# A change to a kernel

A Trainium2 kernel in raw Bass. Each change is traced through the code before it is run; then its result is given, and at the end why.

## The inputs

From the reference program:

~~~python
D_MODEL = 1024
BATCH = 1
SEQ = 1024
DEPTH = 1
DEC_BATCH = 8
DEC_SEQ = 1
PAST_LEN = 2048
PAGE_SIZE = 128
H_A = 8
HD_A = 64
D_A = H_A * HD_A
D_LORA_W = 64
D_LORA_A = 64
D_LORA_G = 128
GN_EPS = 64e-5
H_Q = 8
H_KV = 2
G_Q = H_Q // H_KV
HD_B = 64
D_B = H_Q * HD_B
WINDOW = 128
ATTN_BLOCK = 128
N_KEYS = 128
N_EXPERTS = N_KEYS * N_KEYS
PEER_HEADS = 8
PEER_DKEY = 256
PEER_HALF = PEER_DKEY // 2
PEER_TOPK = 16
PEER_BLOCK = 128
OFF_R = 0
OFF_K = OFF_R + D_A
OFF_V = OFF_K + D_A
OFF_WD = OFF_V + D_A
OFF_AD = OFF_WD + D_LORA_W
OFF_GD = OFF_AD + D_LORA_A
SHIFT_W = OFF_GD + D_LORA_G
OFF_Q = SHIFT_W
OFF_KB = OFF_Q + D_B
OFF_VB = OFF_KB + H_KV * HD_B
OFF_GA = OFF_VB + H_KV * HD_B
OFF_GB = OFF_GA + D_MODEL
D_IN = OFF_GB + D_MODEL
N_MOD = 6
LN_EPS = 1e-5
DEEPNORM_ALPHA = (2.0 * DEPTH) ** 0.25
DEEPNORM_BETA = (8.0 * DEPTH) ** -0.25
NEG_INF = -1e30
kernel_name = 'rwkv7_swa_sink_peer_deepnorm_step'
~~~

The reference program's inputs, by name, type and shape:

~~~text
x_prompt: float32 [1, 1024, 1024]
x_sample: float32 [8, 1, 1024]
state_wkv: float32 [1, 8, 8, 64, 64]
state_shift: float32 [1, 8, 1792]
cache_k_win: float32 [1, 8, 128, 2, 64]
cache_v_win: float32 [1, 8, 128, 2, 64]
c_prompt: float32 [1, 1024]
c_sample: float32 [8, 1024]
ln_in_g: float32 [1024]
ln_in_b: float32 [1024]
w_ada: float32 [1, 1024, 6144]
b_ada: float32 [1, 6144]
w_in: float32 [1, 1024, 4608]
mu_shift: float32 [1, 1792]
rwkv_w0: float32 [1, 512]
rwkv_w2: float32 [1, 64, 512]
rwkv_a0: float32 [1, 512]
rwkv_a2: float32 [1, 64, 512]
rwkv_g2: float32 [1, 128, 512]
rwkv_k_k: float32 [1, 512]
rwkv_k_a: float32 [1, 512]
rwkv_r_k: float32 [1, 8, 64]
rwkv_gn_g: float32 [1, 512]
rwkv_gn_b: float32 [1, 512]
attn_sinks: float32 [1, 8]
w_pa: float32 [1, 512, 1024]
w_pb: float32 [1, 512, 1024]
w_o: float32 [1, 1024, 1024]
ln1_g: float32 [1, 1024]
ln1_b: float32 [1, 1024]
peer_wq: float32 [1, 1024, 2048]
peer_sub_keys: float32 [1, 2, 128, 128]
peer_u: float32 [1, 16384, 1024]
peer_v: float32 [1, 16384, 1024]
ln2_g: float32 [1, 1024]
ln2_b: float32 [1, 1024]
~~~

## The kernel

This version passes the check below. Parts that the changes do not touch are left out, as marked.

~~~python
from contextlib import ExitStack
import concourse.bass as bass
from concourse import mybir
F32 = mybir.dt.float32
F32R = mybir.dt.float32r
BF16 = mybir.dt.bfloat16
U32 = mybir.dt.uint32
ALU = mybir.AluOpType
ACT = mybir.ActivationFunctionType
AX_X = mybir.AxisListType.X
P = 128
D = 1024
KD = D // P
TP = 1024
NS = 8
# ... lines 16 to 21 left out
C = 64
# ... lines 23 to 27 left out
WIN = 128
NB = TP // WIN
NEG = -1e30
NH = 8
TOPK = 16
NKEY = 128
SCALE = HD ** -0.5
CONST = {}
VEC = {}
def _layout(table, names):
    at = 0
    for name, n in names:
        table[name] = (at, n)
# ... lines 41 to 50 stand in the diff
SH_M, SC_M, GT_M, SH_F, SC_F, GT_F = (8 * i for i in range(6))
def carry(eng, sem):
    eng.sem_inc(sem, 1)
# ... lines 54 to 68 left out
        self.tag, self.at, self.ns, self.before = tag, at, ns, before
# ... lines 70 to 79 left out
def kernel_program(nc, io):
    with ExitStack() as top:
        def sb(stack, name, shape, dt=F32):
            return stack.enter_context(nc.sbuf_tensor(name, shape, dt))
        def pb(stack, name, shape, dt=F32):
            return stack.enter_context(nc.psum_tensor(name, shape, dt))
# ... lines 86 to 91 left out
            return sems
        def sems(stack, *names):
            out = [nc.alloc_semaphore(n) for n in names]
# ... lines 95 to 107 stand in the diff
        for s, n in enumerate(("dh", "dl")):
            env[n] = nc.alloc_sbuf_tensor_at(n, [P, KD, TDN], F32R, offset=dense_at + s * 4 * KD * TDN)
        env["hf"] = nc.alloc_sbuf_tensor_at("hf_b", [P, KD, TDN], F32, offset=dense_at + 4 * KD * TDN)
        env["keys_at"] = nc.sbuf_base
        env["keys"] = sb(top, "keys", [P, 2, P])
        env["qt"] = sb(top, "qt", [P, NH, P])
        env["keys_loaded"], env["q_loaded"] = sems(top, "keys_loaded", "q_loaded")
        env["beside"] = Beside(None, io, {})
        with ExitStack() as first:
            ha = sb(first, "ha", [P, KD, TS])
            env["c"] = sb(first, "c", [P, KD, 1 + NS])
            x = sb(first, "x", [P, KD, T])
            x_at = nc.sbuf_base - 4 * KD * T
# ... lines 121 to 136 left out
            env["early"] = Early(nc, sb, sems, first, PART_A)
            attention(**env, part=PART_A, x_at=x_at)
            output_and_queries(**env, ha=ha, x_at=x_at)
        with ExitStack() as rest:
            sparse = env["sparse"] = Sparse(nc, io, sb, sems, rest, consts)
            env["feed"] = Feed(BESIDE_INTERVAL)
            env["select"] = Select(nc, sb, pb, sems, rest, consts, sparse, env["keys"], env["qt"], env["keys_loaded"], env["q_loaded"])
# ... lines 144 to 146 left out
            with ExitStack() as second:
# ... lines 148 to 158 left out
                    rwkv_inputs(**env, part=PART_B, h=hb, w=w, w_loaded=w_loaded, x_stored=None)
                    rwkv_scan(**env, part=PART_B, h=hb)
                    rwkv_samples(**env, part=PART_B)
# ... lines 162 to 168 stand in the diff
            peer_down(**env)
W_IN_AT = 217056
class Early:
# ... lines 172 to 184 left out
    at, n = CONST[name]
    return consts[:, at:at + n]
def vec(vecs, name, k=None):
    at, n = VEC[name]
# ... lines 189 to 192 left out
class Ada:
    def __init__(self, nc, sb, pb, sems, ph, consts, vecs, mod, c, slabs, first, count, tag):
        self.nc, self.consts, self.vecs, self.mod, self.c = nc, consts, vecs, mod, c
        self.slabs, self.slots, self.first, self.count = slabs, len(slabs), first, count
        self.row = sb(ph, f"row_{tag}", [P, 2, ADA])
# ... lines 198 to 200 left out
        self.cleared, self.summed, self.row_ready, self.turned, self.biased = sems(
# ... lines 202 to 207 left out
    def clear(self, dve):
        self.nc.vector.memset(self.row_ps[:], 0.0).then_inc(self.cleared, 1)
    def product(self, pe, n):
        pe.wait_ge(self.loaded[n % self.slots], 16 * (n // self.slots + 1))
        if n == 0:
            pe.wait_ge(self.cleared, 1)
# ... lines 214 to 228 left out
    def rows(self, act, n):
# ... lines 230 to 232 left out
        self.nc.scalar.activation(self.row[:, n % 2], self.row_ps[:], ACT.Copy).then_inc(self.row_ready, 1)
    def bias(self, dve, scale_at):
        V = self.nc.vector
        at, size = 2 * self.first, 2 * self.count
# ... lines 237 to 330 left out
class Norm:
    def __init__(self, nc, sb, pb, sm, ph, consts, vecs, x, name):
        self.nc, self.consts, self.vecs, self.x, self.name = nc, consts, vecs, x, name
        self.mean = sb(ph, f"mean_{name}", [P, NT, TN])
# ... lines 335 to 344 left out
    def sums(self, out, src):
        for k in range(KD):
            mm = self.nc.tensor.matmul(out[:, 0:TN], col(self.consts, "mean"), src[:, k], start=k == 0, stop=k == KD - 1)
        return mm
    def sum_mean(self, pe, t):
        if t >= 2:
            pe.wait_ge(self.mean_ready, t)
        self.sums(self.mean_ps[t % 2], self.tile(t)).then_inc(self.mean_summed, 1)
# ... lines 353 to 394 left out
        at = slice(TP // 2, TP // 2 + NS)
# ... lines 396 to 399 left out
def rwkv_inputs(nc, io, sb, pb, sems, consts, vecs, part, h, ya, ob, kt, kh, bh, vt, sgd, pc, w, w_loaded, x_stored, last, edge, beside,
# ... lines 401 to 425 left out
    with ExitStack() as ph:
        tag = part.tag
        w_small = sb(ph, f"w_small_{tag}", [P, NP, P])
        before = sb(ph, "before", [P, 14, NS]) if part.ns else None
# ... lines 430 to 435 left out
        ps = [pb(ph, f"ps{s}_{tag}", [P, part.nt, 512]) for s in range(2)]
# ... lines 437 to 663 left out
        self.nc, self.io, self.part, self.h = nc, io, part, h
        self.w = sb(ph, "w_side", [P, 2, KD, P])
        self.out = sb(ph, "side_out", [P, 2, part.nt, part.tn])
        self.ps = pb(ph, "side_ps", [P, 512])
# ... lines 668 to 694 left out
        for at in products:
# ... lines 696 to 712 left out
def rwkv_scan(nc, io, sb, pb, sm, consts, part, h, ya, kt, kh, bh, vt, pc, state, beside, **_):
    NL = len(LEVELS)
    with ExitStack() as ph:
        tag = part.tag
        room = sb(ph, f"scan_room_{tag}", [P, SCAN_ROOM])
        at = [0]
        def rows(*shape):
# ... lines 720 to 734 left out
        level = rows(NL, NP, C)
# ... lines 736 to 936 left out
                        V.scalar_tensor_tensor(inv[slot][:, q], inv[slot][:, q], -1.0, mask("ident64"), ALU.mult, ALU.add)\
# ... lines 938 to 993 left out
def rwkv_samples(nc, io, sb, pb, sems, consts, vecs, mod, part, c, ya, ob, kt, kh, bh, vt, sgd, beside, ws=None, x_at=None, **_):
    tag, TPH = part.tag, part.tp
    with ExitStack() as ph:
        if part.ns:
# ... lines 998 to 1003 left out
            WAYS = ((part1, 0), (part2, NP), (part1, 2 * NP))
# ... lines 1005 to 1021 left out
        def samples(t):
# ... lines 1023 to 1031 left out
        with nc.Block(no_gpsimd_drain=True) as block:
# ... lines 1033 to 1049 left out
            def _(pe):
                M = nc.tensor.matmul
                def sample_sums(way, p):
                    src, first = WAYS[way]
# ... lines 1054 to 1231 left out
def attention(nc, io, sb, pb, sm, sems, consts, part, ob, early, beside, x_at=None, **_):
    tag, tp, t_all = part.tag, part.tp, part.t
    with ExitStack() as at:
# ... lines 1235 to 1242 left out
        with ExitStack() as ph:
# ... lines 1244 to 1264 left out
            with nc.Block(no_gpsimd_drain=True) as block:
# ... lines 1266 to 1307 left out
                def _(pe):
# ... lines 1309 to 1314 left out
                            mm = nc.tensor.transpose(pt_ps[:, n, 0], vx[:, b * P:(b + 1) * P], col(consts, "ident"))
# ... lines 1316 to 1326 left out
                    def values(b):
                        slot = b % 2
                        pe.wait_ge(exped, b * 9 + 8)
                        for half in range(2):
                            if b or half:
                                pe.wait_ge(p_taken, b * 2 + half)
                            else:
                                pe.wait_ge(v_taken, len(rounds))
                            for c in range(4):
                                for q in range(2):
                                    mm = nc.tensor.transpose(pt_ps[:, c, q], prob[slot][:, 4 * half + c, q * WIN:(q + 1) * WIN],
                                                             col(consts, "ident"))
                            mm.then_inc(p_turned, 1)
                        pe.wait_ge(p_taken, b * 2 + 2)
                        if b:
                            pe.wait_ge(o_taken, b)
                        for kv in range(2):
                            for c in range(NP):
                                for q in range(2):
                                    mm = nc.tensor.matmul(o_ps[:, kv, c], prob_t[:, 4 * kv + c, q],
                                                          vtok[:, b + q, kv * HD:(kv + 1) * HD], start=q == 0, stop=q == 1)
                        mm.then_inc(o_summed, 1)
                        pe.wait_ge(o_ready, b + 1)
                        for c in range(NP):
                            mm = nc.tensor.transpose(ot_ps[:, c], o[:, c].rearrange("p a b -> p (a b)"), col(consts, "ident"))
                        mm.then_inc(o_turned, 1)
# ... lines 1353 to 1356 left out
                        beside.tensor(pe, "values", b)
# ... lines 1358 to 1360 left out
                def _(act):
# ... lines 1362 to 1373 left out
                    def values(b):
                        for half in range(2):
                            act.wait_ge(p_turned, b * 2 + half + 1)
                            if b and half == 0:
                                act.wait_ge(o_summed, b)
                            S.activation(prob_t[:, 4 * half:4 * half + 4], pt_ps[:], ACT.Copy).then_inc(p_taken, 1)
                        if b + 1 < NB:
                            exp(b + 1)
                        act.wait_ge(o_turned, b + 1)
                        S.activation(ob[:, :, b * WIN:(b + 1) * WIN], ot_ps, ACT.Copy).then_inc(o_taken, 1)
# ... lines 1384 to 1426 left out
def sample_attention(nc, io, sb, pb, sm, consts, q_all, k_new, v_new, kc, vc, rel, loaded, ob, tp):
    with ExitStack() as ph:
# ... lines 1429 to 1434 left out
        row = sb(ph, "self_row", [1, 64])
        ones = sb(ph, "ones_row", [1, P])
# ... lines 1437 to 1468 left out
                nc.tensor.transpose(v_ps[:], v_new, col(consts, "ident")).then_inc(pe_step, 1)
                pe.wait_ge(dve_step, 5)
                pe.wait_ge(act_step, 2)
                nc.tensor.transpose(s_ps[:, 0:WIN], s_t[:].rearrange(flat), col(consts, "ident"))
# ... lines 1473 to 1475 left out
                nc.tensor.transpose(pt_ps[:], s[:, 0:WIN], col(consts, "ident")[0:64, 0:64]).then_inc(pe_step, 1)
                nc.tensor.transpose(row_ps[:], s[:, WIN:], col(consts, "ident")[0:64, 0:64]).then_inc(pe_step, 1)
# ... lines 1478 to 1529 left out
def merge_stage(nc, io, sb, pb, sems, ph, part, ya, ob, mh, ml, early, x, x_back, beside):
    SETS = 3
    tag, nt, tn = part.tag, part.nt, part.tn
    ORDER = [(m, t) for m in range(KD) for t in range(nt)]
    half = sb(ph, f"merge_half_{tag}", [P, 2, 2, tn])
    whole = half[:, :, 0]
    ps = [[pb(ph, f"merge_ps{s}{q}_{tag}", [P, 512]) for q in range(2)] for s in range(SETS)]
# ... lines 1537 to 1609 left out
TSP = 512
TDN = TP - TSP
TS = TSP + NS
SAMPLES = TSP // P
# ... lines 1614 to 1620 left out
class Output:
    def __init__(self, nc, io, sb, pb, sems, ph, consts, vecs, mod, part, x, mh, ml, hf, raw, o_loaded, at=None):
        self.nc, self.io, self.consts, self.vecs, self.mod, self.part = nc, io, consts, vecs, mod, part
# ... lines 1624 to 1631 left out
        self.size = part.t // 2
        self.extra = sb(ph, f"sample_part_{tag}", [P, KD, NS])
        self.ps = [pb(ph, f"wo_ps{s}_{tag}", [P, nt, 512]) for s in range(2)]
# ... lines 1635 to 1682 left out
    def mean(self, pe, j):
# ... lines 1684 to 1689 left out
            mm = self.nc.tensor.matmul(self.mean_ps[:, 0:self.size], col(self.consts, "mean"), self.tile(j)[:, k], start=k == 0, stop=k == KD - 1)
# ... lines 1691 to 1703 left out
            mm = self.nc.tensor.matmul(self.var_ps[:, 0:self.size], col(self.consts, "mean"), self.square(j)[:, k], start=k == 0, stop=k == KD - 1)
# ... lines 1705 to 1720 left out
        at = j * self.size
# ... lines 1722 to 1727 left out
        at = self.part.at + j * self.size
        sp.wait_ge(self.scaled, (j + 1) * KD)
        sp.dma_start(self.io["x_saved"][:, :, at:at + self.size], self.tile(j)).then_inc(self.x_stored, 16)
def output_and_queries(nc, io, sb, pb, sems, consts, vecs, mod, ha, x_at, ya, ob, mix_at, early, keys, qt, keys_loaded, q_loaded, beside, **_):
# ... lines 1732 to 1735 left out
    with ExitStack() as ph:
        x = nc.alloc_sbuf_tensor_at("x_a", [P, KD, TS], F32, offset=x_at)
        raw, rows = (nc.alloc_sbuf_tensor_at(n, [P, 2, KD, P], F32, offset=x_at + 4 * KD * TS + q * 8 * KD * P)
# ... lines 1739 to 1758 left out
        with nc.Block() as block:
            @block.sync
            def _(sp):
# ... lines 1762 to 1765 left out
                def store_rows(i):
                    at, size = members(i)
# ... lines 1768 to 1796 left out
            def _(pe):
                def turn(i):
                    at, size = members(i)
# ... lines 1800 to 1806 left out
                            mm = nc.tensor.transpose(row_ps[f][0:size, k], hf[:, f * HALF + k, at:at + size], col(consts, "ident"))
# ... lines 1808 to 1837 left out
            def _(act):
# ... lines 1839 to 1844 left out
                def turned_rows(i):
                    _, size = members(i)
# ... lines 1847 to 1904 left out
def output_dense(nc, io, sb, pb, sems, consts, vecs, mod, ya, ob, mix_at, early, dh, dl, hf, beside, **_):
    part = PART_B
    HALF = KD // 2
    with ExitStack() as ph:
# ... lines 1909 to 1917 left out
        with nc.Block(no_gpsimd_drain=True) as block:
# ... lines 1919 to 1942 left out
            def _(act):
# ... lines 1944 to 1956 left out
                for f in range(2):
                    k = slice(f * HALF, (f + 1) * HALF)
                    act.wait_ge(o.modulated, 2 * KD)
                    nc.scalar.activation(dh[:, k], hf[:, k], ACT.Copy).then_inc(d_high, 1)
# ... lines 1961 to 1985 left out
RU, RV = 4, 8
GRP = 4
# ... lines 1988 to 1993 stand in the diff
        self.idx_u = sb(ph, "idx_u", [P, SAMPLES, P], U32)
        self.idx_v = sb(ph, "idx_v", [P, SAMPLES, P], U32)
        self.idx_sm = sb(ph, "idx_sm", [P, NS], U32)
        self.gate = sb(ph, "pick_gate", [P, SAMPLES, P])
        self.gate_sm = sb(ph, "gate_sm", [P, NS])
        self.dots = sb(ph, "dots", [P, 2, P])
# ... lines 2000 to 2006 stand in the diff
        self.v_landed = sems(ph, *(f"v{s}_landed" for s in range(RV)))
        (self.cleared, self.idx_ready, self.turned_ready, self.xt_loaded, self.dotted, self.gelu_done, self.weighed,
         self.w_turned, self.diag_ready, self.v_used, self.ff_taken, self.ff_stored, self.carried) = sems(
            ph, "diag_cleared", "idx_ready", "idx_v_ready", "xt_loaded", "dotted", "pick_gelu", "pick_weighed",
            "pick_turned", "diag_ready", "v_used", "ff_taken", "ff_stored", "sparse_carried")
    def early_rows(self, sb, ph):
# ... lines 2013 to 2023 stand in the diff
            V.memset(t[:], 0.0).then_inc(self.cleared, 1)
    def load_rows(self, sp, i):
        if i >= 2:
            sp.wait_ge(self.dotted, i * P)
        sp.dma_start(self.rows(i), self.io["h_rows"][i * P:(i + 1) * P]).then_inc(self.xt_loaded, 16)
    def gather_u(self, pool, n):
# ... lines 2030 to 2038 left out
        else:
# ... lines 2040 to 2044 left out
            if t == 0:
                pool.wait_ge(self.turned_ready, SAMPLES + 1)
# ... lines 2047 to 2049 left out
    def gather_v(self, pool, n):
        if n >= RV:
            pool.wait_ge(self.v_used, (n - RV) // GRP + 1)
# ... lines 2053 to 2056 left out
        self.nc.gpsimd.indirect_dma_start(self.v[:, n % RV], None, self.io["v"],
                                          bass.IndirectOffsetOnAxis(ap=index, axis=0)).then_inc(self.v_landed[n % RV], 16)
# ... lines 2059 to 2064 left out
    def dot(self, dve, n):
# ... lines 2066 to 2079 left out
        V.tensor_tensor_reduce(self.u[:, n % RU], self.u[:, n % RU], self.rows(i), 1.0, 0.0, ALU.mult, ALU.add,
                               accum_out=self.dots[:, i % 2, k:k + 1]).then_inc(self.dotted, 1)
    def gelu(self, act, i):
        if i == SAMPLES:
            act.wait_ge(self.dotted, U_SAMPLES + 2 * NS)
            self.nc.scalar.activation(self.weight_sm[:], self.dots_sm[:], ACT.Gelu).then_inc(self.gelu_done, 1)
# ... lines 2086 to 2088 left out
            act.wait_ge(self.w_turned, i - 1)
        self.nc.scalar.activation(self.weight[:, i % 2], self.dots[:, i % 2], ACT.Gelu).then_inc(self.gelu_done, 1)
    def weigh(self, dve, i):
# ... lines 2092 to 2100 stand in the diff
        pe.wait_ge(self.weighed, i + 1)
        self.nc.tensor.transpose(ps, self.weight[:, i % 2], col(self.consts, "ident")).then_inc(self.w_turned, 1)
    def spread(self, act, i, ps, taken):
        act.wait_ge(self.w_turned, i + 1)
# ... lines 2105 to 2112 stand in the diff
        n = g * GRP
        samples = n >= V_SAMPLES
        i = n // P
        first, last = (g % 8 == 0, g % 8 == 7) if not samples else (n == V_SAMPLES, n > V_SAMPLES)
        for m in range(n, n + GRP):
            pe.wait_ge(self.v_landed[m % RV], 16 * (m // RV + 1))
        if g == 0:
            pe.wait_ge(self.cleared, 3)
        if samples:
            pe.wait_ge(self.weighed, SAMPLES + 1)
        elif g % (P // GRP) == 0:
            pe.wait_ge(self.diag_ready, i + 1)
        if first and g:
            pe.wait_ge(self.ff_taken, g // 8)
        carry(pe, self.carried)
# ... lines 2128 to 2148 stand in the diff
        self.samples = sparse and i == SAMPLES
        self.at = i * P if sparse else TS + i * P
        self.n = NS if self.samples else P
# ... lines 2152 to 2159 left out
NGRP = P // GRP
# ... lines 2161 to 2180 left out
        for step in range(STEPS):
# ... lines 2182 to 2190 left out
class Feed:
# ... lines 2192 to 2201 left out
        self.step = 0
# ... lines 2203 to 2205 left out
        self.values = False
# ... lines 2207 to 2300 left out
    def weights(self, now, out, turn=True):
        cost = self.flush(now, out)
        for i, (what, at) in list(self.stage.items()):
            if at <= now and ("weigh", i) not in [e for _, _, e in self.later]:
                if i == SAMPLES:
                    self.weighted[i] = now
                    self.stage.pop(i)
                elif turn and self.gv * GRP >= i * P:
                    out.append(("turn_weights", i))
                    self.weighted[i] = now + 3.0
                    self.stage.pop(i)
        return cost
# ... lines 2313 to 2344 left out
def plan_beside(feed):
    beats = {}
    now = 0.0
    first = [("rows", 0), ("rows", 1), ("scores", 0, 0), ("scores", 0, 1), ("scores", 0, 2), ("scores", 0, 3)]
    for cut, gap, room in cuts():
        out = beats[cut] = first
        first = []
# ... lines 2352 to 2372 left out
        self.select, self.io, self.beats = select, io, beats
# ... lines 2374 to 2390 left out
    feed.interval, feed.values = UP_INTERVAL, True
# ... lines 2392 to 2444 left out
        self.top = -(-nc.sbuf_base // 32) * 32
        g1 = place("g_back1", [P, TDN // GS, GLOAD, GS], F32, offset=self.top)
        self.size = (self.top - nc.sbuf_base) // 4 + TDN * GLOAD
# ... lines 2448 to 2461 left out
class Select:
    FREE = 4 * (2 * NJ * NKEY + 3 * NJ * TOPK + NH * NSUM + 2 * NH * TOPK + 8 * NH * TOPK + NH * TOPK)
    def __init__(self, nc, sb, pb, sems, ph, consts, sparse, keys, qt, keys_loaded, q_loaded):
        self.nc, self.consts, self.sparse = nc, consts, sparse
        self.keys, self.qt, self.keys_loaded, self.q_loaded = keys, qt, keys_loaded, q_loaded
        at = nc.sbuf_base
        sb(ph, "align", [P, (-(at // 4)) % 8 + 8])
        self.at = nc.sbuf_base
        assert self.at % 32 == 0
        self.s_in = sb(ph, "scores", [P, NJ, NKEY])
        self.s2 = sb(ph, "rest", [P, NJ, NKEY])
# ... lines 2473 to 2477 left out
        self.top = sb(ph, "top", [P, NH, TOPK])
# ... lines 2479 to 2506 left out
    def on_sync(self, sp, io, e):
        if e[0] == "query":
            _, m, half = e
# ... lines 2510 to 2524 left out
    def on_tensor(self, pe, e):
        nc = self.nc
        ident = col(self.consts, "ident")
# ... lines 2528 to 2557 left out
        S = self.nc.scalar
# ... lines 2559 to 2591 left out
    def steps(self, kind):
# ... lines 2593 to 2597 left out
        iota = col(self.consts, "iota16")[0:n].unsqueeze(1).unsqueeze(1).to_broadcast(wide)
# ... lines 2599 to 2631 left out
        for a0, a1, nb, at in ((0, AFIRST, TOPK, 0), (AFIRST, TOPK, AFIRST, EARLY)):
# ... lines 2633 to 2719 left out
def peer_up(nc, io, sb, pb, sems, consts, dh, dl, sparse, feed, ahead, start, select, **_):
    order = plan_up(feed)
    select.count(order)
    with ExitStack() as ph:
# ... lines 2724 to 2727 left out
        ps = [pb(ph, f"hid_ps{s}", [P, TDN]) for s in range(2)]
        slots = sb(ph, "slots", [P, 2, 3, P])
        first = sb(ph, "first", [P, 2, GRP, NKEY])
# ... lines 2731 to 2739 left out
        with nc.Block(no_gpsimd_drain=True) as block:
            @block.sync
            def _(sp):
# ... lines 2743 to 2754 left out
                for e in order:
# ... lines 2756 to 2773 left out
                    elif e[0] == "query":
                        _, m, half = e
# ... lines 2776 to 2796 left out
            def _(pe):
                pe.wait_ge(select.keys_loaded, 16)
                for e in order:
# ... lines 2800 to 2810 left out
                    elif e[0] == "sum_gates":
                        g = e[1]
                        pe.wait_ge(first_ready, GRP * (g + 1))
# ... lines 2814 to 2823 left out
            def _(act):
                S = nc.scalar
                for e in order:
                    if e[0] == "split_u":
# ... lines 2828 to 2831 left out
                        S.activation(uh[:, b % RING], raw[:, b % 2], ACT.Copy).then_inc(u_high, 1)
                    elif e[0] == "finish_u":
# ... lines 2834 to 2837 left out
                        S.activation(hid[:, b % 2], ps[b % 2][:], ACT.Copy if b < NQ else ACT.Gelu).then_inc(finished, 1)
# ... lines 2839 to 2852 left out
                    elif e[0] == "take_gates":
# ... lines 2854 to 2858 left out
                        S.activation(gates[:, b % 2, :, g % GB * GRP:(g % GB + 1) * GRP],
                                     g_ps[g % 2][:].rearrange("p t k -> p k t"), ACT.Copy).then_inc(g_taken, 1)
# ... lines 2861 to 2863 left out
            def _(dve):
                V = nc.vector
                sparse.clear(dve)
                for e in order:
                    if e[0] == "gates":
# ... lines 2869 to 2875 left out
                        iota = col(consts, "iota")
# ... lines 2877 to 2880 left out
                        V.tensor_tensor(second[:, g % 2], iota.unsqueeze(1).to_broadcast([P, GRP, NKEY]),
                                        slots[:, d % 2, 1, at:at + GRP].unsqueeze(2).to_broadcast([P, GRP, NKEY]),
# ... lines 2883 to 2888 left out
                        V.tensor_tensor(ul[:, b % RING], raw[:, b % 2], uh[:, b % RING].bitcast(F32), ALU.subtract)\
                            .then_inc(u_low, 1)
                    else:
# ... lines 2892 to 2899 stand in the diff
ON_DVE = 5
def plan_down(feed):
# ... lines 2902 to 2909 left out
    def ends(turn):
        nonlocal folded
        while folded <= SAMPLES and feed.step >= (folded * NSTEP + NSTEP if folded < SAMPLES else SAMPLES * NSTEP + 1):
            later.append((now + 6.0, ("back", folded)))
            later.append((now + 13.0, ("fold", folded, 0)))
            later.append((now + 15.0, ("fold", folded, 1)))
            folded += 1
            if folded > SAMPLES:
                later.append((now + 16.0, ("load_dense",)))
                at = now + 18.0
                for group in ((0, 1), (2,)):
                    for stage in range(5):
                        for t in group:
                            later.append((at, ("end", t, stage)))
                            at += 2.5
                later.append((at, ("alpha",)))
        while later and later[0][0] <= now and (turn or later[0][1][0] != "fold"):
            out.append(later.pop(0)[1])
    def sparse_work(turn):
        nonlocal now
        ends(turn)
        while True:
            feed.issue(now, out)
            feed.weights(now, out, turn)
            now += feed.groups(now, out) * 0.95
            if not feed.dots(now, out):
# ... lines 2936 to 2943 stand in the diff
            if p + 1 < PAIRS and q in (2, 5):
                c = (p + 1) * GR + q // 4
                out += [("low_v", c), ("low_w", c)]
# ... lines 2947 to 2957 stand in the diff
    out += [("join", m) for m in BLOCKS]
    for stage in range(5):
        out += [("end", t, stage) for t in (3, 4)]
    return out
def peer_down(nc, io, sb, pb, sems, consts, vecs, mod, dh, dl, sparse, feed, ahead, start, select, keys_at, **_):
    order = plan_down(feed)
    fills = {}
    for e in order:
        if e[0] in ("turn_weights", "fold") or (e[0] == "piece" and e[3] >= KEPT):
            fills[e[:3]] = len(fills)
    with ExitStack() as ph:
        sb(ph, "value_room", [P, ahead.size])
# ... lines 2970 to 2977 left out
        rows = start.raw
# ... lines 2979 to 2983 left out
        kept_ps = [pb(ph, f"kept_ps{m}", [P, TDN]) for m in range(KEPT)]
        turn_ps = select.flat_ps
        (v_high, v_low, weighted, w_high, w_low, summed, taken, cleared, kept, last_summed,
         xs_loaded, xd_loaded, r0, r1, ff_turned, ff_scaled, ff_added, dense_scaled, joined, ln_mean, ln_centred, ln_squared, ln_var,
         ln_root, ln_inverted, ln_multiplied, ln_scaled, ln_scaled_act, y_stored) = sems(
# ... lines 2989 to 2991 left out
            "ln_mean", "ln_centred", "ln_squared", "ln_var", "ln_root", "ln_inverted", "ln_multiplied", "ln_scaled", "ln_scaled_act",
            "y_stored")
        v_loaded, h_loaded, g_loaded, r_loaded = ahead.v_loaded, ahead.h_loaded, ahead.g_loaded, (r0, r1)
        def members(i):
            return (i * P, P) if i < SAMPLES else (TSP, NS)
        def end_tile(t):
            which, at, n, _ = ENDS[t]
# ... lines 2999 to 3005 stand in the diff
                for e in order:
                    if e == ("load_v", 2):
# ... lines 3008 to 3021 left out
                    elif e[0] == "rows":
                        sparse.load_rows(sp, e[1])
                    elif e[0] == "take":
                        sparse.store(sp, e[1])
# ... lines 3026 to 3032 stand in the diff
                            .then_inc(r_loaded[i % 2], 16)
                    elif e[0] == "load_dense":
                        sp.wait_ge(sparse.v_used, (V_SAMPLES + NS) // GRP)
                        sp.dma_start(xd, io["x_saved"][:, :, TS:T]).then_inc(xd_loaded, 16)
                    elif e[0] == "end" and e[2] == 4:
                        t = e[1]
                        _, _, n, at = ENDS[t]
# ... lines 3040 to 3046 stand in the diff
                for e in order:
                    if e[0] == "gather_u":
# ... lines 3049 to 3052 left out
            def _(act):
                S = nc.scalar
                for e in order:
                    if e[0] == "split_v":
# ... lines 3057 to 3061 left out
                        S.activation(vh[:, s, r], v_raw[:, c % 2], ACT.Copy).then_inc(v_high, 1)
                    elif e[0] == "weigh_v":
# ... lines 3064 to 3068 left out
                        S.activation(wh[:, s, r], prod[:, c % 2], ACT.Copy).then_inc(w_high, 1)
# ... lines 3070 to 3075 left out
                    elif e[0] == "alpha":
                        act.wait_ge(xd_loaded, 16)
                        for m in BLOCKS:
                            S.activation(xd[:, m], xd[:, m], ACT.Copy, scale=ALPHA).then_inc(dense_scaled, 1)
                    elif e[0] == "end" and e[2] == 2:
                        t = e[1]
                        act.wait_ge(ln_centred, t + 1)
                        act.wait_ge(sparse.v_used, (V_SAMPLES + NS) // GRP)
# ... lines 3084 to 3086 left out
                    elif e[0] == "end" and e[2] == 3:
# ... lines 3088 to 3091 left out
                        S.activation(rstd[:, t % 2, 0:ENDS[t][2]], end_ps(t, 1), ACT.Sqrt, bias=col(consts, "ln_eps")).then_inc(ln_root, 1)
# ... lines 3093 to 3100 left out
            def _(pe):
                for e in order:
                    if e[0] == "piece":
# ... lines 3104 to 3110 left out
                        ps = turn_ps if whole else kept_ps[m]
# ... lines 3112 to 3124 left out
                    elif e[0] == "fold":
# ... lines 3126 to 3130 left out
                        for k in range(HALF):
                            mm = nc.tensor.transpose(turn_ps[:, k * P:k * P + n], rows[0:n, i % 2, f * HALF + k],
                                                     col(consts, "ident")[0:n, 0:n])
                        mm.then_inc(ff_turned, 1)
                    elif e[0] == "end" and e[2] in (0, 3):
                        t = e[1]
                        if e[2] == 0:
                            pe.wait_ge(sparse.ff_taken, SAMPLES * NSTEP + 1)
                            if t < SPARSE_ENDS:
                                pe.wait_ge(ff_added, 2 * (SAMPLES + 1))
                            else:
                                pe.wait_ge(joined, KD)
                            if t >= 2:
                                pe.wait_ge(ln_root, t - 1)
                            src, half, done = end_tile(t), 0, ln_mean
                        else:
                            pe.wait_ge(ln_squared, t + 1)
                            src, half, done = square[:, t % 2, :, 0:ENDS[t][2]], 1, ln_var
                        for k in range(KD):
                            mm = nc.tensor.matmul(end_ps(t, half), col(consts, "mean"), src[:, k], start=k == 0, stop=k == KD - 1)
# ... lines 3151 to 3158 left out
            def _(dve):
                V = nc.vector
                for m in range(KD - KEPT):
                    V.memset(acc[:, m], 0.0).then_inc(cleared, 1)
                sums = kept_joined = 0
                for e in order:
# ... lines 3165 to 3187 left out
                        V.tensor_tensor(wl[:, s, r], prod[:, c % 2], wh[:, s, r].bitcast(F32), ALU.subtract)\
                            .then_inc(w_low, 1)
                    elif e[0] == "add":
# ... lines 3191 to 3199 stand in the diff
                    elif e[0] == "weigh":
                        sparse.weigh(dve, e[1])
                    elif e[0] == "fold":
# ... lines 3203 to 3206 left out
                        gate = mod[:, g_at, 0:1].to_broadcast([P, HALF, n]) if i < SAMPLES else mod[:, g_at, 1:]
# ... lines 3208 to 3217 left out
                    elif e[0] == "join":
# ... lines 3219 to 3221 left out
                        else:
# ... lines 3223 to 3226 left out
                            else:
                                dve.wait_ge(kept, PAIRS)
# ... lines 3229 to 3236 left out
                    elif e[0] == "end" and e[2] == 4:
# ... lines 3238 to 3240 left out
                        dve.wait_ge(ln_root, t + 1)
# ... lines 3242 to 3254 left out
        at, n = CONST[name]
# ... lines 3256 to 3259 left out
    put("ident64", np.tile(i64, (2, 1)))
# ... lines 3261 to 3270 left out
    put("iota", np.tile(np.arange(P), (P, 1)))
    put("iota16", np.tile(np.arange(16), (P, 1)))
# ... lines 3273 to 3277 left out
def _host_inputs(v):
# ... lines 3279 to 3289 left out
    first = v["x_prompt"][0, 0:TSP]
# ... lines 3291 to 3298 left out
        at, n = VEC[name]
# ... lines 3300 to 3320 left out
    rows = np.arange(P)[:, None] % 32
# ... lines 3322 to 3335 left out
    first = np.where(np.arange(2 * WIN) < WIN, NEG, b)
# ... lines 3337 to 3348 left out
def kernel(**inputs):
# ... lines 3350 to 3354 left out
    io = {n: nc.dram_tensor("in_" + n, a.shape, mybir.dt.from_np(a.dtype), kind="ExternalInput").ap()
          for n, a in arrays.items()}
# ... lines 3357 to 3359 left out
    io["ff_rows"] = nc.dram_tensor("ff_rows", [TS, D], F32, kind="Internal").ap()
# ... lines 3361 to 3365 left out
        io[n] = nc.dram_tensor("out_" + n, shape, F32, kind="ExternalOutput").ap()
    kernel_program(nc, io)
    r = run_bass_kernel_spmd(nc, [{"in_" + n: a for n, a in arrays.items()}], core_ids=[0]).results[0]
    def rows(a):
# ... lines 3370 to 3379 left out
~~~

## The check

Each version is built for the chip and then run in the instruction-level simulator with its race detector on. The run must end, and the outputs must be finite and agree with the reference within bounds. A version can fail by a data race, a semaphore race, a deadlock, NaN or inf, wrong values, a read of memory that it has not written, or a refusal by the build. The simulator fills memory that was never written with NaN and refuses most reads of bytes that still belong to an earlier tile. The race detector takes semaphore waits and drains, with what follows from them, as order. Queue order serves between TensorE's matmuls and transposes, except in the row-tile case below; on another engine it does not order a compute instruction's write after an earlier compute instruction's read, whatever the distance. It also counts as data races, when nothing orders them, two engines on one PSUM bank and 32-partition quadrant, reads included; two matmuls from different row tiles of one tiling mode into one bank and quadrant; and two Pool instructions in which different Q7 cores both read or both write the same 16 partitions, the cores being counted from each operand's start partition. A wait on an engine's compute instruction covers its earlier compute instructions. Most reads of SBUF or PSUM bytes last written under another tensor's name are refused, padding included.

## Change 1, to the kernel above

~~~diff
--- before.py
+++ after.py
@@ -41,10 +41,10 @@
         at += n
     return at
 LEVELS = (2, 4, 8, 16, 32)
-NCONST = _layout(CONST, [("ident", 128), ("ident64", 64), ("headsum", 128), ("mean", 128), ("headmean", 128),
+NCONST = _layout(CONST, [("ident", 128), ("mean", 128), ("iota", 128), ("iota16", 16), ("fold", 1 + NS), ("ones", 1),
+                         ("ln_eps", 1), ("gn_eps", 1), ("ident64", 64), ("headsum", 128), ("headmean", 128),
                          ("upper", 64), ("upper_incl", 64), ("first_u", 64), ("first_l", 64)]
-                 + [(f"level{s}", 64) for s in LEVELS]
-                 + [("iota", 128), ("iota16", 16), ("fold", 1 + NS), ("ones", 1), ("ln_eps", 1), ("gn_eps", 1)])
+                 + [(f"level{s}", 64) for s in LEVELS])
 NVEC = _layout(VEC, [("ln_in_g", 8), ("ln_in_b", 8), ("ln_1_g", 8), ("ln_1_b", 8), ("ln_2_g", 8), ("ln_2_b", 8),
                      ("b_ada", NMOD), ("mu", 14), ("w0", 4), ("a0", 4), ("k_k", 4), ("k_a", 4), ("r_k", 4),
                      ("gn_g", 4), ("gn_b", 4)])
@@ -95,13 +95,16 @@
             nc.all_engine_barrier()
             stack.callback(nc.clear_and_free_semaphores, out)
             return out
-        consts = sb(top, "consts", [P, NCONST])
         vecs = sb(top, "vecs", [P, NVEC])
         mod = sb(top, "mod", [P, NMOD, 1 + NS])
+        consts = sb(top, "consts", [P, NCONST])
+        spare_at = nc.sbuf_base - 4 * (NCONST - CONST["ident64"][0])
         env = dict(nc=nc, io=io, sb=sb, pb=pb, sm=sm, sems=sems, consts=consts, vecs=vecs, mod=mod)
         env["state"] = sb(top, "state", [P, NP, C])
         env["last"] = sb(top, "last", [P, 14, 1 + NS])
         env["edge"] = sb(top, "edge", [P, 14])
+        env["spare_at"] = -(-spare_at // 32) * 32
+        assert env["spare_at"] + 4 * 512 <= nc.sbuf_base
         sb(top, "dense_room", [P, 2 * KD * TDN])
         dense_at = nc.sbuf_base - 8 * KD * TDN
         hb = nc.alloc_sbuf_tensor_at("hb", [P, KD, TDN], F32, offset=dense_at)
@@ -162,7 +165,7 @@
                 env["early"] = Early(nc, sb, sems, second, PART_B)
                 attention(**env, part=PART_B)
                 output_dense(**env)
-            sparse.values(sb, pb, rest)
+            sparse.values(sb, pb, rest, env["spare_at"])
             env["start"] = Start(nc, sb, sems, rest)
             env["ahead"] = Ahead(nc, sb, sems, rest, env["select"].at)
             peer_up(**env)
@@ -1988,6 +1991,7 @@
 NSTEP = 4
 U_SAMPLES = TSP
 V_SAMPLES = TSP
+FF_STORES = 16 * 2 * GRP
 class Sparse:
     def __init__(self, nc, io, sb, sems, ph, consts):
         self.nc, self.io, self.consts = nc, io, consts
@@ -2000,7 +2004,7 @@
         self.dots_sm = sb(ph, "dots_sm", [P, NS])
         self.weight = sb(ph, "pick_weight", [P, 2, P])
         self.weight_sm = sb(ph, "weight_sm", [P, NS])
-        self.diag_sm = sb(ph, "diag_sm", [P, NS, NS])
+        self.diag_sm = sb(ph, "diag_sm", [P, (NS + 1) * 2 * NS])
         self.u = sb(ph, "u_rows", [P, RU, D])
         self.xt = sb(ph, "x_rows", [P, D])
         self.u_landed = sems(ph, *(f"u{s}_landed" for s in range(RU)))
@@ -2013,11 +2017,18 @@
         self.xt_first = sb(ph, "x_rows_first", [P, D])
     def rows(self, i):
         return (self.xt if i else self.xt_first)[:]
-    def values(self, sb, pb, ph):
-        self.diag = sb(ph, "diag", [P, P, NS])
+    def values(self, sb, pb, ph, ff_at):
+        self.diag = sb(ph, "diag", [P, (P + 1) * 2 * NS])
         self.v = sb(ph, "v_rows", [P, RV, D])
-        self.ff = sb(ph, "ff_out", [P, 2, 512])
-        self.ff_ps = pb(ph, "ff_ps", [P, 2, 512])
+        self.ff = self.nc.alloc_sbuf_tensor_at("ff_out", [P, 512], F32, offset=ff_at)
+        self.ff_ps = pb(ph, "ff_ps", [P, 512])
+    @staticmethod
+    def weights(diag):
+        return diag[:, NS:-NS].rearrange("p (t c) -> p t c", c=2 * NS)[:, :, 0]
+    @staticmethod
+    def window(diag, t, half):
+        at = 2 * NS * t + NS * (1 - half) - t % NS
+        return diag[:, at:at + 2 * NS]
     def clear(self, dve):
         V = self.nc.vector
         for t in (self.diag, self.diag_sm, self.ff_ps):
@@ -2092,9 +2103,8 @@
         dve.wait_ge(self.gelu_done, i + 1)
         if i == SAMPLES:
             dve.wait_ge(self.cleared, 3)
-            diagonal = self.diag_sm[:].rearrange("p (a b) m -> p a (b m)", b=2)[:, :, 0:2 * NS:NS + 1]
-            self.nc.vector.tensor_tensor(diagonal, self.weight_sm[:].rearrange("p (a b) -> p a b", b=2),
-                                         self.gate_sm[:].rearrange("p (a b) -> p a b", b=2), ALU.mult).then_inc(self.weighed, 1)
+            self.nc.vector.tensor_tensor(self.weights(self.diag_sm), self.weight_sm[:], self.gate_sm[:], ALU.mult)\
+                .then_inc(self.weighed, 1)
             return
         self.nc.vector.tensor_tensor(self.weight[:, i % 2], self.weight[:, i % 2], self.gate[:, i], ALU.mult).then_inc(self.weighed, 1)
     def turn(self, pe, i, ps):
@@ -2105,8 +2115,7 @@
         act.wait_ge(self.cleared, 3)
         if i >= 1:
             act.wait_ge(self.v_used, i * (P // GRP))
-        diagonal = self.diag[:].rearrange("p (q m) c -> p q (m c)", m=NS)[:, :, 0:NS * NS:NS + 1]
-        self.nc.scalar.activation(diagonal, ps.rearrange("p (q m) -> p q m", m=NS), ACT.Copy).then_inc(self.diag_ready, 1)
+        self.nc.scalar.activation(self.weights(self.diag), ps, ACT.Copy).then_inc(self.diag_ready, 1)
         act.wait_ge(self.diag_ready, i + 1)
         act.sem_inc(taken, 1)
     def combine(self, pe, g):
@@ -2128,21 +2137,24 @@
         for half in range(2):
             for j in range(GRP):
                 t = self.token(n + j)
-                w = self.diag_sm[:, t] if samples else self.diag[:, t]
-                mm = self.nc.tensor.matmul(self.ff_ps[32 * j:32 * j + NS, half], w,
-                                           self.v[:, (n + j) % RV, half * 512:(half + 1) * 512], start=first, stop=last)
+                w = self.window(self.diag_sm if samples else self.diag, t, half)
+                mm = self.nc.tensor.matmul(self.ff_ps[32 * j:32 * j + 2 * NS], w,
+                                           self.v[:, (n + j) % RV, half * 512:(half + 1) * 512],
+                                           start=first and half == 0, stop=last and half == 1)
         mm.then_inc(self.v_used, 1)
     def take(self, act, step):
         act.wait_ge(self.v_used, step * 8 + (8 if step < SAMPLES * NSTEP else 2))
         if step:
-            act.wait_ge(self.ff_stored, 64 * step)
+            act.wait_ge(self.ff_stored, FF_STORES * step)
         self.nc.scalar.activation(self.ff[:], self.ff_ps[:], ACT.Copy).then_inc(self.ff_taken, 1)
     def store(self, sp, step):
         sp.wait_ge(self.ff_taken, step + 1)
         for j in range(GRP):
             at, size = (step * 32 + j * NS, NS) if step < SAMPLES * NSTEP else (TSP + 2 * j, 2)
-            sp.dma_start(self.io["ff_rows"][at:at + size], self.ff[32 * j:32 * j + size].rearrange("p h n -> p (h n)"))\
-                .then_inc(self.ff_stored, 16)
+            for half in range(2):
+                row = 32 * j + half * NS
+                sp.dma_start(self.io["ff_rows"][at:at + size, half * 512:(half + 1) * 512], self.ff[row:row + size])\
+                    .then_inc(self.ff_stored, 16)
 class Kind:
     def __init__(self, m, sparse, i):
         self.m, self.sparse, self.i = m, sparse, i
@@ -2892,8 +2904,8 @@
                         select.on_vector(dve, e)
 GR = 2
 PAIRS = NKEY // GR
-KEPT = 5
-BLOCKS = (5, 0, 1, 6, 2, 3, 7, 4)
+KEPT = 6
+BLOCKS = (6, 0, 1, 2, 7, 3, 4, 5)
 TL = 256
 ENDS = (("s", 0, TL, 0), ("s", TL, TL, TL), ("s", TSP, NS, TSP), ("d", 0, TL, TS), ("d", TL, TL, TS + TL))
 SPARSE_ENDS = 3
@@ -2936,8 +2948,6 @@
                 return
     for p in range(PAIRS):
         for q, block in enumerate(BLOCKS):
-            if q == 0 and p:
-                out.append(("add", p - 1, BLOCKS[6]))
             if p + 1 < PAIRS and q in (1, 4):
                 c = (p + 1) * GR + q // 4
                 out += [("split_v", c), ("weigh_v", c)]
@@ -2947,11 +2957,10 @@
                 if c + 2 < NKEY:
                     out.append(("load_v", c + 2))
             out.append(("piece", p, q, block))
-            if q in (1, 4):
+            if q in (1, 5):
                 out.append(("add", p, BLOCKS[q - 1]))
             now += POSITION
-            sparse_work(q in (1, 2, 4, 5))
-    out.append(("add", PAIRS - 1, BLOCKS[6]))
+            sparse_work(q in (1, 2, 5, 6))
     while not feed.done() or later or folded <= SAMPLES:
         now += 1.0
         sparse_work(True)
@@ -2999,7 +3008,9 @@
             return (xs if which == "s" else xd)[:, :, at:at + n]
         def end_ps(t, half):
             n = ENDS[t][2]
-            return sparse.ff_ps[:, t % 2, half * TL:half * TL + n]
+            if t < SPARSE_ENDS:
+                return sparse.ff_ps[:, t % 2 * TL:t % 2 * TL + n]
+            return kept_ps[t % 2][:, half * TL:half * TL + n]
         with nc.Block(no_gpsimd_drain=True) as block:
             @block.sync
             def _(sp):
@@ -3026,7 +3037,7 @@
                     elif e[0] == "back":
                         i = e[1]
                         at, n = members(i)
-                        sp.wait_ge(sparse.ff_stored, 64 * (NSTEP * (i + 1) if i < SAMPLES else NSTEP * SAMPLES + 1))
+                        sp.wait_ge(sparse.ff_stored, FF_STORES * (NSTEP * (i + 1) if i < SAMPLES else NSTEP * SAMPLES + 1))
                         if i >= 2:
                             sp.wait_ge(ff_turned, 2 * (i - 1))
                         sp.dma_start(rows[0:n, i % 2], io["ff_rows"][at:at + n].rearrange("p (k n) -> p k n", k=KD))\
@@ -3040,7 +3051,7 @@
                         sp.wait_ge(ln_scaled, ON_DVE * (t + 1))
                         sp.wait_ge(ln_scaled_act, (KD - ON_DVE) * (t + 1))
                         sp.dma_start(io["y_out"][:, :, at:at + n], end_tile(t)).then_inc(y_stored, 16)
-                sp.wait_ge(sparse.ff_stored, 64 * (SAMPLES * NSTEP + 1))
+                sp.wait_ge(sparse.ff_stored, FF_STORES * (SAMPLES * NSTEP + 1))
                 sp.wait_ge(y_stored, 16 * len(ENDS))
             @block.gpsimd
             def _(pool):
@@ -3191,9 +3202,9 @@
                         _, p, m = e
                         sums += 1
                         dve.wait_ge(summed, sums)
-                        dve.wait_ge(cleared, 3 + max(0, sums - 3))
+                        dve.wait_ge(cleared, KD - KEPT + max(0, sums - (KD - KEPT)))
                         V.tensor_tensor(acc[:, m - KEPT], acc[:, m - KEPT], turn_ps, ALU.add).then_inc(cleared, 1)
-                        dve.wait_ge(cleared, 3 + sums)
+                        dve.wait_ge(cleared, KD - KEPT + sums)
                         dve.sem_inc(taken, 1)
                     elif e[0] == "dot":
                         sparse.dot(dve, e[1])
~~~

### Trace

1. The diff, in order.
- `NCONST`: columns reordered, `ident64` and the scan masks last.
- Top allocation: `consts` goes after `mod`; new `spare_at`, and an assert for 2048 bytes.
- `sparse.values`: takes `spare_at`.
- `FF_STORES = 16 * 2 * GRP`.
- `diag_sm` becomes 144 columns and `diag` 2064; `ff_out` becomes [P, 512] at the spare address; `ff_ps` goes from two PSUM banks to one; new `weights` and `window`.
- `weigh`, `spread`: write through `weights`.
- `combine`: M = 16, both halves in one bank. `take` and `store`: eight stores per step.
- `KEPT` 5 to 6, new `BLOCKS`, positions of `add` and of the turns.
- `end_ps`: sparse ends share the one `ff_ps` bank; dense ends use `kept_ps`.
- `back` and the last wait use `FF_STORES`; the `cleared` counts use `KD - KEPT`.

2. Constants. `ident`, `mean`, `iota` are 3 × 128 = 384, plus 16, 9, 1, 1, 1 = 412, so `ident64` starts at 412. The tail is 64 + 128 + 128 + 4 × 64 + 5 × 64 = 896 columns, 3584 bytes. `ff_out` needs 2048 plus at most 31 of rounding, inside the tail. Does anything in the late phases still read the tail? The printed reads there are `ident`, `mean`, `iota`, `iota16` and `ln_eps`, all below 412. `take` writes `ff_out` under its own name before `store` reads it, and the scans sit in earlier blocks. This closes for the printed lines.

3. Window arithmetic for the prompt. `weights` puts token t at column 8 + 16t. `window` starts at 16t + 8(1 - half) - t%8, so the weight sits at window row 8·half + t%8. For t = 0, half 1, the start is 0. For t = 127, half 0, the start is 2033 and the end 2049, below 2064. Weights lie 16 columns apart, so a 16-column window holds exactly one; the rest are zeros from `clear`. `store` reads `32 * j + half * NS` for eight rows, which matches.

4. Accumulation in one bank. At g = 0 the four half-0 matmuls have start True, one per quadrant j. Half 1 then has start False and accumulates onto the same rows 32j..32j+15 and the same 512 columns. The Trainium skill's PSUM page says the start clears bits per bank and written quadrant, so the four tiles are independent. Half 1 adds zeros to rows 0..7 and half 0 adds zeros to rows 8..15. Rows above 15 of each quadrant were memset, so `take` reads written data. The next start waits for `ff_taken, g // 8`: 1 at g = 8, 16 at g = 128. This holds.

5. Samples. Does the row still match there? The old `diagonal` for `diag_sm` took flat indices 0 and 9 of each 16, so sample t = 2a + b had its weight in column b = t%2, and the output landed in row 32j + t%2. The store still reads two rows per j: `(TSP + 2 * j, 2)`, from `32 * j + half * NS`. The new `window` uses `t % NS`, which is t itself for t in 0..7. The body of `token` is left out, but eight distinct samples need eight distinct t, and only t = 0 and t = 1 give rows 0 and 1. For quadrant j = 1, which must carry samples 2 and 3, the products land in rows 34 and 35 while rows 32 and 33 are stored. Those rows hold finite zeros from the zero weights. Samples 2 to 7 therefore lose their expert sum: a wrong value in the output.

6. Store counts. FF_STORES is 16 × 2 × 4 = 128, and each step issues 8 DMAs of 16. `take` at step 1 waits for 128, `back` 0 for 512, and the last wait is 128 × 17 = 2176. Each wait names the full total of the steps it needs, and a later step's stores wait for `ff_taken`, whose `take` first waits for all stores before, so it closes.

7. Banks. In `peer_down`, `kept_ps` has six, plus `flat_ps` and `ff_ps`: 8. Before it was 5 + 1 + 2 = 8. It fits. The SBUF growth in `Sparse` is 320 bytes in `diag_sm` and 4160 in `diag` less 4096 of `ff_out`, 384 in all; the total cannot be formed.

8. Blocks. Positions 0 and 4 carry blocks 6 and 7, the two with m >= KEPT. Adds at q = 1 and 5 take `BLOCKS[0]` = 6 and `BLOCKS[4]` = 7. The waits on `cleared` are 2, 2, 3, 4 for sums 1 to 4; sums 3 (block 6 again) needs the two memsets and the first add, 3. Turns are allowed after q = 1, 2, 5, 6, outside the spans in which `turn_ps` waits for its add. This closes.

9. `end_ps` for sparse ends. For t = 0 it is columns 0..255 of `ff_ps`, for t = 1 columns 256..511, for t = 2 columns 0..7, whatever `half` is. Mean and variance share columns; the variance matmul waits for `ln_squared, t + 1`, after the mean was consumed, so the reuse within one t closes. All three tiles are now in one bank, where t%2 formerly chose the bank.

10. Do tiles 0 and 1 meet in that bank? The plan emits, per group (0, 1), stage by stage, t = 0 then t = 1. TensorE runs mean(0), then mean(1). The printed waits before mean(1) are `ff_taken` 17 and `ff_added` 10; the `ln_root` wait needs `t >= 2`. Neither depends on the reader of mean(0), signalled by `ln_centred`. The reader's own lines are left out, so the stage 3 pair is checked as well.

11. Stage 3: TensorE issues var(0) on `ln_squared` 1, then var(1) on `ln_squared` 2. ScalarE reads `end_ps(t, 1)` in the `ACT.Sqrt` line. Its squares for t = 0 and 1 are queued before sqrt(0), so `ln_squared` 2 arrives without sqrt(0) being done. var(1) then writes the bank that sqrt(0) reads on the same quadrants, columns 256..511 against 0..255.

12. Could a longer wait on ScalarE (its lines are partly left out) order that pair? A third pair does not depend on it. mean(2) waits only for `ln_root` 1, which is sqrt(0). sqrt(1) reads columns 256..511 of the bank while mean(2) writes columns 0..7, and the end code has no wait from mean(2) to `ln_root` 2. The PSUM page says disjoint columns of one bank and quadrant still collide, and the check counts this as a data race.

13. Dense ends use `kept_ps[0]` and `kept_ps[1]` after `joined` reaches KD, one bank per t, so they stay apart.

14. Two faults stand. The bank conflict between TensorE and a reader of the sparse ends is met while the run goes on, from unordered accesses in the normalisation tail. The misplaced sample rows give finite wrong numbers, seen only when outputs are compared. The race ranks first: the forecast is a data race on the `ff_ps` bank, with wrong sample values behind it.

Verdict before the run: it fails with a data race (chance of passing: 3 in 100).

### Result

The version failed with a data race.

~~~text
PsumBankConflict: PSUM bank conflict (core 0): DVE READ(ff_ps) and the earlier PE WRITE(ff_ps) both use PSUM bank 1, partitions 0-31, and nothing orders them: the earlier instruction is PE instruction #14843 and engine DVE is only synchronized with PE instructions through #14829.
Prior Instruction I-33592 :  PE Matmult out=[dt.float32@ff_ps_set+256:[[512, 128], [1, 256]]] in=[dt.float32@x_sparse_set+3896:[[4160, 128], [1, 256]], dt.float32@consts_set+128:[[1308, 128], [1, 128]]] start_tensor_calc=False stop_tensor_calc=True tile_size=(128, 128) tile_position=(0, 0)  update:S[ln_mean]++1
Current Instruction I-35871 : DVE TensorTensor wait:S[ln_mean]>=1 out=[dt.float32@x_sparse_set:[[4160, 128], [520, 8], [1, 256]]] in=[dt.float32@x_sparse_set:[[4160, 128], [520, 8], [1, 256]], dt.float32@ff_ps_set:[[512, 128], [0, 8], [1, 256]]] op=AluOpType.subtract  update:S[ln_centred]++1
~~~

## Trying a fix

Step 10 found it: prior I-33592 is mean(1), writing `ff_ps` columns from 256; current I-35871 reads mean(0), waiting only for `ln_mean` 1. Steps 11 and 12 name the sibling pairs. One bank requires one tile at a time. Step 5's sample rows are mended too.

~~~diff
--- before.py
+++ after.py
@@ -2027,6 +2027,6 @@
         return diag[:, NS:-NS].rearrange("p (t c) -> p t c", c=2 * NS)[:, :, 0]
     @staticmethod
-    def window(diag, t, half):
-        at = 2 * NS * t + NS * (1 - half) - t % NS
+    def window(diag, t, half, rows):
+        at = 2 * NS * t + NS * (1 - half) - t % rows
         return diag[:, at:at + 2 * NS]
     def clear(self, dve):
@@ -2138,5 +2138,5 @@
             for j in range(GRP):
                 t = self.token(n + j)
-                w = self.window(self.diag_sm if samples else self.diag, t, half)
+                w = self.window(self.diag_sm if samples else self.diag, t, half, 2 if samples else NS)
                 mm = self.nc.tensor.matmul(self.ff_ps[32 * j:32 * j + 2 * NS], w,
                                            self.v[:, (n + j) % RV, half * 512:(half + 1) * 512],
@@ -2930,5 +2930,5 @@
                 later.append((now + 16.0, ("load_dense",)))
                 at = now + 18.0
-                for group in ((0, 1), (2,)):
+                for group in ((0,), (1,), (2,)):
                     for stage in range(5):
                         for t in group:
@@ -3152,5 +3152,7 @@
                             else:
                                 pe.wait_ge(joined, KD)
-                            if t >= 2:
+                            if 0 < t < SPARSE_ENDS:
+                                pe.wait_ge(ln_root, t)
+                            elif t >= 2:
                                 pe.wait_ge(ln_root, t - 1)
                             src, half, done = end_tile(t), 0, ln_mean
~~~

Each sparse tile finishes its root before the next mean, so `ff_ps` has no overlapping users. The plan emits that root first, which avoids a cyclic wait; a bare wait could deadlock. Dense ends keep their order and waits. Sample weights return to row t%2; the last window ends at 135 of 144. Likely harmless are the left-out stage lines, which may assume paired tiles. A hidden fault after the tail remains possible. Chance of passing: 85 in 100.

The patched version passed the check.

The run confirms that the patched version passes, sample values included; it was not run on a chip. The split and the waits cure the bank conflict and give up the overlap of tiles 0 and 1. "One bank requires one tile at a time" is too strong: each two engines' uses of the bank need only be ordered, one way or the other, which other interleavings could also supply. No run tested the sample-row hunk alone. The forecast rightly marked the left-out stage lines as a guess.

## Why change 1 failed

The rule, in the check and in the Trainium skill's PSUM page, is that two engines must not use one bank and quadrant unordered, even at disjoint columns. Before the change `t % 2` chose the bank, and mean(2) waited for `ln_root` 1.

A chip would be harmed when the accesses overlap: the PSUM page reports `PSUM_COLLISION` and wrong reads at disjoint columns. Not run on a chip.

The trace in hindsight. The forecast of a data race was right. Steps 9 to 12 decided it, and they hold. Step 10 left the reader of mean(0) open because its lines are left out; the message settles it as the DVE subtract. The pairs of steps 11 and 12 fit the printed waits and the planned order, but ScalarE's own waits before the root are left out, and no run shows these pairs.

Step 5's second fault, sample weights shifted by `t % NS` where two rows are stored, was not reached by the failing run. The patched version passes 2 for samples as `rows` of `window`. Step 5 also leaned on the unprinted `token`; the passing run agrees with its reading, though no run had the fault alone.

To carry over. When PSUM tiles that alternated between banks are packed as column halves of one bank, check that every matmul into it and every other engine's use of it in the same quadrant, whichever tile is meant, are ordered one way or the other, that uses by two reading engines are ordered as well, and that the issue order lets each wait be met.
